# A change to a kernel

A Trainium2 kernel in raw Bass. Each change is traced through the code before it is run; then its result is given, and at the end why.

## The inputs

From the reference program:

~~~python
D_MODEL = 1024
BATCH = 1
SEQ = 512
DEPTH = 1
MEM_LEN = 256
RMS_EPS = 1e-6
RW_HEADS = 8
RW_HEAD_DIM = 64
RW_WIDTH = RW_HEADS * RW_HEAD_DIM
DECAY_LORA = 64
AAA_LORA = 64
LNX_EPS = 64e-5
L2_EPS = 1e-12
SW_HEADS = 8
SW_KV_HEADS = 2
SW_GROUP = SW_HEADS // SW_KV_HEADS
SW_HEAD_DIM = 64
SW_WIDTH = SW_HEADS * SW_HEAD_DIM
SW_KV_WIDTH = SW_KV_HEADS * SW_HEAD_DIM
WINDOW = 128
BLOCK = 128
ROPE_THETA = 10000.0
NEG_INF = -1e30
X_HEADS = 4
X_HEAD_DIM = 128
X_WIDTH = X_HEADS * X_HEAD_DIM
N_BRANCHES = 3
IN_SPLITS = (RW_WIDTH, RW_WIDTH, RW_WIDTH, DECAY_LORA, AAA_LORA, RW_WIDTH,
             SW_WIDTH, SW_KV_WIDTH, SW_KV_WIDTH, SW_WIDTH,
             X_WIDTH, X_WIDTH,
             N_BRANCHES * D_MODEL)
IN_WIDTH = sum(IN_SPLITS)
N_MEM = 256
A_HEADS = 8
HEAD_DIM = 64
A_WIDTH = A_HEADS * HEAD_DIM
IDX_HEADS = 4
IDX_DIM = 64
TOPK_MAX = 256
Q_BLOCK = 128
B_GROUPS = 8
B_WIDTH = D_MODEL - A_WIDTH
CONV_B_WIDTH = 31
MIX_WIDTH = A_WIDTH + B_WIDTH
D_FF = 2816
def setup_inputs(seed=0):
    out = dict(first_inputs(seed))
    for name, value in second_inputs(seed + 1).items():
        if name != "x":
            out[name + "_2"] = value
    return out
def setup_inputs(seed=0):
    import zlib
    import numpy as np
    out = dict(_drawn_inputs(seed))
    spreads = {}
    factors = {'mem_norm_g': 8.0,
     'w2': 3.443,
     'a0': 2.819,
     'k_k': 3.345,
     'lnx_g': 2.698,
     'lnx_b': 8.0,
     'q_norm_g': 8.0,
     'k_norm_g': 8.0,
     'sinks': 8.0,
     'xq_norm_g': 8.0,
     'xk_norm_g': 8.0,
     'norm_mix_g_2': 3.431,
     'conv_b_b_2': 3.574,
     'ln_b_g_2': 5.698,
     'ln_b_b_2': 7.142,
     'norm_cross_g_2': 8.0,
     'norm_mem_g_2': 8.0,
     'norm_ffn_g_2': 3.988,
     'ffn_conv_b_2': 6.032,
     'norm_final_g_2': 2.952}
    for name, (base, spread) in spreads.items():
        noise = np.random.default_rng([zlib.crc32(name.encode()), seed]).standard_normal(out[name].shape)
        drawn = base * np.exp(spread * noise) if base else spread * noise
        out[name] = __import__('jax').numpy.asarray(drawn.astype(out[name].dtype))
    for name, factor in factors.items():
        out[name] = (out[name] * factor).astype(out[name].dtype)
    return out
~~~

## The kernel

This version passes the check below. Parts that the changes do not touch are left out, as marked.

~~~python
import math
from contextlib import ExitStack
import numpy as np
import concourse.bass as bass
from concourse import mybir
P = 128
T = 512
NT = T // P
D = 1024
KD = D // P
M = 256
HD = 64
C = 64
RW = 4
FF = 2816 // P
TAPS, FTAPS = 31, 3
TOPK = min(256, T // 4)
SEL = NT - 1
RING = 4
PB = 8
MASKED = -1e30
TAKEN = -3.3e38
EXP_HALF = math.exp(-0.5)
LN_SHIFT = 30
TWO_PI = (6.28125, 1014.0 / 2 ** 19, 2 * math.pi - 6.28125 - 1014.0 / 2 ** 19)
ROUND = 1.5 * 2 ** 23
COLS = {}
# ... lines 28 to 35 left out
NCOLS = sum(n for _, n in COLS.values())
CST = {}
# ... lines 38 to 42 left out
NCST = sum(n for _, n in CST.values())
def constants():
    c = np.zeros((P, NCST), np.float32)
    def put(name, a):
        o, n = CST[name]
        c[:, o:o + n] = a.reshape(P, n)
# ... lines 49 to 54 left out
    def rotation(half):
        r = np.zeros((P, P))
        for m in range(P):
            d = m % HD
            if d < half:
                r[m + half, m] = -1
            elif d < 2 * half:
                r[m - half, m] = 1
        return r
# ... lines 64 to 83 left out
    after = np.where(col > row, MASKED, 0.0)
# ... lines 85 to 88 left out
class Signal:
    def __init__(self, sem):
        self.sem, self.n = sem, 0
    def inc(self, ins):
        ins.then_inc(self.sem, 1)
        self.n += 1
def build(nc, xt, memt, mem2t, weights, cols_d, cst_d, wa2_d, pos_d, pos2_d, out_d):
    f32 = mybir.dt.float32
    i32 = mybir.dt.int32
    ALU = mybir.AluOpType
    ACT = mybir.ActivationFunctionType
    AX = mybir.AxisListType.X
    ADD, SUB, MUL, MAX, MIN = ALU.add, ALU.subtract, ALU.mult, ALU.max, ALU.min
    with ExitStack() as ctx:
        def sb(name, shape, dt=f32):
            return ctx.enter_context(nc.sbuf_tensor(name, shape, dt))
        def signal(name):
            return Signal(ctx.enter_context(nc.semaphore(name)))
# ... lines 107 to 114 left out
        tmp = sb("tmp", [P, 4, T])
        small = sb("small", [P, 2, 16])
        ARENA = 31300
        arena = sb("arena", [P, ARENA])
        top = [0]
        def take(*shape):
            n = int(np.prod(shape))
            a = arena[:, top[0]:top[0] + n]
            top[0] += n
            assert top[0] <= ARENA, (top, shape)
            names = "abc"[:len(shape)]
            if len(shape) == 1:
                return a
            return a.rearrange(f"p ({' '.join(names)}) -> p {' '.join(names)}",
                               **{m: s for m, s in zip(names[1:], shape[1:])})
        ya, yb, yc = take(4, T), take(4, T), take(4, T)
        r, k, v = take(4, T), take(4, T), take(4, T)
        kk, bb = take(4, T), take(4, T)
# ... lines 133 to 139 left out
        S, Pr, PT = take(2, T), take(2, T), take(2, T)
# ... lines 141 to 144 left out
        E = [S[:, 0], S[:, 1], Pr[:, 0], Pr[:, 1], PT[:, 0], PT[:, 1]]
# ... lines 146 to 148 left out
        bT, kT, vT = take(T), take(T), take(T)
        aT = take(8, P)
        AB, AK, RB, RK = take(T), take(T), take(T), take(T)
        XX, XT, YT = take(T), take(T), take(T)
        ML = take(2, T)
        WU = take(4, P)
        MT, NN = take(2, 4 * HD), take(2, 4 * HD)
# ... lines 156 to 181 left out
        prod = take(FF, T)
        gpad = take(2, T + FTAPS - 1)
        upr, cv, thf = take(2, T), take(2, T), take(2, T)
        bank = [ctx.enter_context(nc.psum_tensor(f"bank{i}", [P, T], f32)) for i in range(8)]
        def col(name, i=0, n=1, of=cols):
            o, m = COLS[name]
            assert i + n <= m
            return of[:, o + i:o + i + n]
        def con(name, i=0, n=P):
            o, m = CST[name]
            return cst[:, o + i * n:o + (i + 1) * n]
        def tok(t, n=P):
            return slice(t * n, (t + 1) * n)
# ... lines 195 to 200 left out
        v_done, v_read = signal("vbank_done"), signal("vbank_read")
        a_done, a_read = signal("abank_done"), signal("abank_read")
        o_done, o_read = signal("obank_done"), signal("obank_read")
# ... lines 204 to 207 left out
        lora_ready, decay_ready, exps_ready, head_done, rk_ready = (signal(n) for n in (
            "lora_ready", "decay_ready", "exps_ready", "head_done", "rk_ready"))
        th_ready, silu_done = signal("th_ready"), signal("silu_done")
        rope_in, rope_done = signal("rope_in"), signal("rope_done")
        bias_ready, exp_done, p_ready, pt_ready = (signal(n) for n in ("bias_ready", "exp_done", "p_ready", "pt_ready"))
        tm_ready, gram_ready, ml_ready, ml_free, wu_ready, state_ready, y_ready = (signal(n) for n in (
            "tm_ready", "gram_ready", "ml_ready", "ml_free", "wu_ready", "state_ready", "y_ready"))
        inv_ready, mn_ready, av_ready = signal("inv_ready"), signal("mn_ready"), signal("av_ready")
        lnx_ready = signal("lnx_ready")
        merged_ready, gate_used = signal("merged_ready"), signal("gate_used")
        block1_done, glu_ready, glu_used, u_ready = (signal(n) for n in ("block1_done", "glu_ready", "glu_used", "u_ready"))
# ... lines 219 to 228 left out
        def stage(name, *kinds):
            start[name] = len(groups)
            groups.extend(kinds)
        A8, V8, V4 = ("act", KD), ("dve", KD), ("dve", 4)
        EARLY, LATE = (4, 5), (0, 1, 2, 3, 6, 7)
# ... lines 234 to 249 left out
        def reads(who, g):
            return sum(w == who for w, _ in groups[:g + 1])
        def through(stage_, n):
            done = 0
            while done < len(stage_) and 2 * n >= sum(b for _, b in stage_[:done + 1]):
                done += 1
            return done
        def stage_groups(name, after):
            return groups[start[name]:start[after]]
        RECUR = stage_groups("recurrence operands", "gates early")
        GEARLY = stage_groups("gates early", "gates late")
        OUTB = stage_groups("w_out_2 conv", "w_out_2")
        GLATE = stage_groups("gates late", "gates a")
        nblocks = sum(n for _, n in groups)
        assert nblocks == weights.shape[0] * PB, (nblocks, weights.shape)
        NPANEL = nblocks // PB
        last_user = []
        nb = 0
        for g, (_, n) in enumerate(groups):
# ... lines 269 to 287 left out
        def memory_jobs():
            jobs = []
            for hd in range(4):
                for j in range(2):
                    score = [[(xq[:, hd, tok(2 * j + u_)], km[:, hd, :])] for u_ in range(2)]
                    pv = [(lambda o: o[:, 0:2 * P],
                           [(vm[:, s, tok(hd)], lambda pt, s=s: pt[:, 2 * s * P:2 * (s + 1) * P]) for s in range(2)])]
                    dst = yc[:, hd, tok(j, 2 * P)]
                    jobs.append((M, P ** -0.5, score, None, None, pv, lambda o: o[:, 0:2 * P], dst, dst))
            return jobs
# ... lines 298 to 313 left out
        def cross_jobs():
            jobs = []
            for hd in range(4):
                for j in range(2):
                    score = [[(qc[:, 2 * hd + c, tok(2 * j + u_)], k2[:, 2 * hd + c, :]) for c in range(2)] for u_ in range(2)]
                    pv = [(lambda o, c=c: o[:, 2 * c * P:2 * (c + 1) * P],
                           [(v2[:, s, tok(2 * hd + c)], lambda pt, s=s: pt[:, 2 * s * P:2 * (s + 1) * P]) for s in range(2)])
                          for c in range(2)]
                    jobs.append((M, (2 * P) ** -0.5, score, None, None, pv,
                                 lambda o: o[:, :].rearrange("p (c t) -> p c t", c=2),
                                 oc[:, 2 * hd:2 * hd + 2, tok(j, 2 * P)], None))
            return jobs
        block = ctx.enter_context(nc.Block())
        @block.tensor
        def _(pe):
            mm = nc.tensor.matmul
            bufs = {"att": (S, Pr, PT), "sq": kk, "lo": sq}
            def slot(i):
                return bufs["lo"][:, i, :] if i < 4 else bufs["sq"][:, i - 4, :]
            def mean_square(i):
                return bufs["att"][i // 2][:, i % 2, :]
            state = {"block": 0, "group": 0, "v": 0, "a": 0, "o": 0, "sq": 0, "h": 0}
            def weight():
                b = state["block"]
                state["block"] += 1
                p = b // PB
                if b % PB == 0:
                    pe.wait_ge(panel_in[p % RING].sem, 16 * (p // RING + 1))
                return ring[:, p % RING, b % PB, :]
            def dense_bank():
                g = state["group"]
                if g >= 2:
                    who = groups[g - 2][0]
                    pe.wait_ge((dense_act if who == "act" else dense_dve).sem, reads(who, g - 2))
                return bank[g % 2]
            def end_group(last):
                dense_done.inc(last)
                state["group"] += 1
            def dense_pairs(srcs, n=T):
                o = dense_bank()
                for c, src in enumerate(srcs):
                    last = mm(o[:, 0:n], weight(), src, start=c == 0, stop=c == len(srcs) - 1)
                    if c == len(srcs) - 1:
                        end_group(last)
                    if c % 2:
                        yield
            def dense(src, kt=KD, n=T):
                for _ in dense_pairs([src[:, c, :] for c in range(kt)], n):
                    pass
            def dense_normed():
                o = dense_bank()
                for c in range(KD):
                    state["h"] += 1
                    pe.wait_ge(h_ready.sem, state["h"])
                    last = mm(o[:, :], weight(), h[:, c, :], start=c == 0, stop=c == KD - 1)
                end_group(last)
            def stream(list_of_srcs):
                for srcs in list_of_srcs:
                    yield from dense_pairs(srcs)
            def fill(work, pairs=1):
                for _ in range(pairs):
                    next(work, None)
            def finish(work):
                for _ in work:
                    pass
            def dense_tokens(src, tiles, n=P):
                o = dense_bank()
                w = [weight() for _ in range(KD)]
                for t in range(tiles):
                    for c in range(KD):
                        last = mm(o[:, t * n:(t + 1) * n], src[:, c, tok(t)], w[c][:, 0:n], start=c == 0, stop=c == KD - 1)
                end_group(last)
            def other_rows(last):
                pe_rows.inc(last)
                pe.wait_ge(pe_rows.sem, pe_rows.n)
            rings = {"v": (2, v_done, v_read), "a": (4, a_done, a_read), "o": (6, o_done, o_read)}
            def take_bank(kind):
                b0, done, read = rings[kind]
                n = state[kind]
                state[kind] += 1
                if n >= 2:
                    pe.wait_ge(read.sem, n - 1)
                return bank[b0 + n % 2]
            def norm_sums(ones, norms, tiles, n=T):
                for i in range(norms):
                    o = take_bank("a")
                    for c in range(tiles):
                        state["sq"] += 1
                        pe.wait_ge(sq_ready.sem, state["sq"])
                        s = slot(i * tiles + c)
                        last = mm(o[:, 0:n], ones, s[:, 0:n], start=c == 0, stop=c == tiles - 1)
                    a_done.inc(last)
            def single(kind, lhsT, rhs, n=T):
                o = take_bank(kind)
                rings[kind][1].inc(mm(o[:, 0:n], lhsT, rhs, start=True, stop=True))
            att = {"p": 0, "pt": 0}
            def attention(jobs, work=iter(()), rate=3):
                n = len(jobs)
                for i in range(n + 2):
# ... lines 413 to 422 left out
                    if 1 <= i <= n:
                        nk, _, score, *_ = jobs[i - 1]
                        U = len(score)
# ... lines 426 to 487 left out
            pe.wait_ge(lora_ready.sem, 1)
            pe.wait_ge(o_read.sem, state["o"])
            ybs, ycs = ([y[:, c, :] for c in range(4)] for y in (yb, yc))
            work = stream([hs, ybs, hs, ycs] * len(EARLY))
# ... lines 492 to 496 left out
                single("v", con("head_ones"), E[0])
            finish(work)
            work = stream([hs, ybs, hs, ycs] * len(LATE))
            n_gram = n_ml = n_inv = n_av = n_wu = n_mn = 0
            for t in range(NT):
                for src in (bb, kk, k, v):
                    pe.wait_ge(head_done.sem, 4)
                    o = take_bank("a")
                    for i in range(4):
                        last = nc.tensor.transpose(o[:, tok(i)], src[:, i, tok(t)], con("ident"))
                    a_done.inc(last)
                for hb in range(2):
                    heads = [(4 * hb + j, (4 * hb + j) // 2, 64 * (j % 2)) for j in range(4)]
                    for lhs, rhs in ((kk, bb), (bb, kk), (k, kk), (bb, r), (k, r)):
                        o = take_bank("v")
                        for j in (0, 2, 1, 3):
                            hd, i, p0 = heads[j]
                            if j == 1:
                                other_rows(last)
                            last = mm(o[:, tok(j)], lhs[p0:p0 + 64, i, tok(t)], rhs[p0:p0 + 64, i, tok(t)], start=True, stop=True)
                        v_done.inc(last)
                    n_gram += 3
                    pe.wait_ge(gram_ready.sem, n_gram - 1)
                    pe.wait_ge(tm_ready.sem, 4 * (t + 1))
                    o = take_bank("a")
                    for j, (hd, i, p0) in enumerate(heads):
                        last = mm(o[:, j * HD:(j + 1) * HD], AK[:, tok(j)], vT[:, tok(hd, HD)], start=True, stop=True)
                    a_done.inc(last)
                    for l in range(1, 6):
                        n_ml += 1
                        pe.wait_ge(ml_ready.sem, n_ml)
                        if l > 1:
                            pe.wait_ge(inv_ready.sem, n_inv)
                        o = take_bank("a")
                        for j in range(4):
                            last = mm(o[:, tok(j)], ML[:, n_ml % 2, tok(j)], XX[:, tok(j)], start=True, stop=True)
                        a_done.inc(last)
                        fill(work)
                        pe.wait_ge(y_ready.sem, n_ml)
                        if l < 5:
                            o = take_bank("v")
                            for j in range(4):
                                last = mm(o[:, tok(j)], XT[:, tok(j)], YT[:, tok(j)], start=True, stop=True)
                            v_done.inc(last)
                        o = take_bank("v")
                        for j in range(4):
                            last = mm(o[:, tok(j)], YT[:, tok(j)], XT[:, tok(j)], start=True, stop=True)
                        v_done.inc(last)
                        n_inv += 1
                        fill(work)
                    pe.wait_ge(inv_ready.sem, n_inv)
                    n_av += 1
                    pe.wait_ge(av_ready.sem, n_av)
                    o = take_bank("a")
                    for j, (hd, i, p0) in enumerate(heads):
                        last = mm(o[:, tok(j)], XT[:, tok(j)], aT[:, hd, :], start=True, stop=True)
                    a_done.inc(last)
                    n_wu += 1
                    pe.wait_ge(wu_ready.sem, n_wu)
                    pe.wait_ge(gram_ready.sem, 3 * n_wu)
                    o = take_bank("v")
                    for j, (hd, i, p0) in enumerate(heads):
                        last = mm(o[p0:p0 + 64, (j // 2) * P:(j // 2 + 1) * P], WU[:, j, 0:HD], RB[:, tok(j)], start=True, stop=True)
# ... lines 560 to 582 left out
                            mm(o[p0:p0 + 64, q0:q0 + HD], bT[cr, tok(hd, HD)], WU[cr, j, HD:P], start=True, stop=False)
                            last = mm(o[p0:p0 + 64, q0:q0 + HD], kT[cr, tok(hd, HD)], vT[cr, tok(hd, HD)], start=False, stop=True)
                    v_done.inc(last)
                pe.wait_ge(mn_ready.sem, 2 * (t + 1))
                for c in range(2):
                    cc = 2 * t + c
                    if cc == 0:
# ... lines 590 to 602 left out
                            last = mm(o[p0:p0 + 64, i * HD:(i + 1) * HD], MT[p0:p0 + 64, c, i * HD:(i + 1) * HD],
                                      s[p0:p0 + 64, i * HD:(i + 1) * HD], start=True, stop=True)
                        v_done.inc(last)
            finish(work)
            for i in range(4):
                pe.wait_ge(lnx_ready.sem, 1)
                single("v", con("head_ones"), rwy[:, i, :])
# ... lines 610 to 626 left out
            NA = 2 + 5 + 8 + 4 + 4
# ... lines 628 to 661 left out
            finish(work)
            pe.wait_ge(o_read.sem, state["o"])
            for j in range(8):
                dense(mix, 4)
# ... lines 666 to 670 left out
            attention(cross_jobs())
            pe.wait_ge(o_read.sem, state["o"])
            for j in range(8):
                dense(oc)
# ... lines 675 to 684 left out
        def _(act):
            fn = nc.scalar.activation
            bufs = {"att": (S, Pr, PT), "sq": kk, "lo": sq}
            def slot(i):
                return bufs["lo"][:, i, :] if i < 4 else bufs["sq"][:, i - 4, :]
            def mean_square(i):
                return bufs["att"][i // 2][:, i % 2, :]
            st = {"dense": 0, "a": 0, "norm": 0, "th": 0, "p": 0, "pt": 0, "gate": 0}
            mine = [g for g, (w, _) in enumerate(groups) if w == "act"]
            def do(ins, sig=act_chain):
                sig.inc(ins)
                act.wait_ge(sig.sem, sig.n)
            def dense_in():
                g = mine[st["dense"]]
                act.wait_ge(dense_done.sem, g + 1)
                st["dense"] += 1
                return bank[g % 2]
            def a_in():
                st["a"] += 1
                act.wait_ge(a_done.sem, st["a"])
                return bank[4 + (st["a"] - 1) % 2]
            def norms(srcs, tiles, ln_scale, eps, out_bias="zero", n=T, scales=None, refined=False, after=None):
                act.wait_ge(norm_applied.sem, st["norm"])
                for i, s in enumerate(srcs):
# ... lines 709 to 719 left out
                st["norm"] += cnt
            def silu_in(dst):
                o = dense_in()
                n = st["th"]
                if n >= 2:
                    act.wait_ge(silu_done.sem, n - 1)
                do(fn(dst, o[:, :], ACT.Copy, scale=0.5))
                do(fn(thz[:, n % 2], o[:, :], ACT.Tanh, scale=0.5), th_ready)
                dense_act_inc()
                st["th"] += 1
            def dense_act_inc():
                act.sem_inc(dense_act.sem, 1)
                dense_act.n += 1
            def copy_dense(dst, src, **kw):
                do(fn(dst, src, ACT.Copy, **kw), dense_act)
            def raw_tile(n):
                o = dense_in()
                if n >= 2:
                    act.wait_ge(raw_used.sem, n)
                do(fn(raw[:, n % 2, 1:T + 1], o[:, :], ACT.Copy), raw_ready)
                dense_act_inc()
            def gate():
                o = dense_in()
                n = st["gate"]
                st["gate"] += 1
                if n >= 2:
                    act.wait_ge(gate_used.sem, n - 1)
                do(fn(gt[n % 2], o[:, :], ACT.Tanh, scale=0.5), dense_act)
            def read_through(reading, stage_, pairs):
                while reading["done"] < through(stage_, pairs):
                    if stage_[reading["done"]][0] == "act":
                        reading["todo"].pop(0)()
                    reading["done"] += 1
            def attention(jobs, stage_=(), todo=(), rate=3):
                n = len(jobs)
                reading = {"done": 0, "todo": list(todo)}
                for i in range(n + 1):
# ... lines 757 to 769 left out
                    if i >= 1:
# ... lines 771 to 773 left out
                        if st["pt"] > 2:
                            act.wait_ge(o_done.sem, st["pt"] - 2)
                        w = len(score) * nk
                        do(fn(bufs["att"][2][:, (st["pt"] - 1) % 2, 0:w], o[:, 0:w], ACT.Copy), pt_ready)
                        a_read_inc()
                read_through(reading, stage_, 4 * len(stage_))
            def a_read_inc():
                act.sem_inc(a_read.sem, 1)
                a_read.n += 1
# ... lines 783 to 826 left out
            for i in range(4):
                if i:
                    act.wait_ge(head_done.sem, i)
                o = a_in()
                do(fn(E[0], o[:, :], ACT.Tanh, bias=col("w0", i, of=half), scale=0.5), decay_th)
# ... lines 832 to 841 left out
            read_through(reading, GEARLY, 24)
            act.wait_ge(head_done.sem, 4)
            reading = {"done": 0, "todo": [gate] * (2 * len(LATE))}
            level = 0
            act.wait_ge(o_read.sem, 24)
            for t in range(NT):
                if t:
                    act.wait_ge(mn_ready.sem, 2 * t)
                for dst in (bT, aT[:, :, 0:HD], kT, vT):
                    o = a_in()
                    src = o[:, :] if dst is not None and len(dst.shape) == 2 else o[:, :].rearrange("p (h d) -> p h d", h=8)
                    do(fn(dst, src, ACT.Copy), tm_ready)
                    a_read_inc()
                for hb in range(2):
                    o = a_in()
                    do(fn(aT[:, 4 * hb:4 * hb + 4, HD:P], o[:, 0:4 * HD].rearrange("p (h d) -> p h d", h=4), ACT.Copy), av_ready)
                    a_read_inc()
                    for l in range(1, 6):
                        o = a_in()
                        do(fn(YT, o[:, :], ACT.Copy), y_ready)
                        a_read_inc()
                        read_through(reading, GLATE, 2 * level)
                        level += 1
                    o = a_in()
                    if 2 * t + hb:
                        act.wait_ge(mn_ready.sem, 2 * t + hb)
                    do(fn(WU, o[:, :].rearrange("p (h d) -> p h d", h=4), ACT.Copy), wu_ready)
                    a_read_inc()
            read_through(reading, GLATE, 6 * 12)
            act.wait_ge(lnx_ready.sem, 5)
            bufs["lo"] = gn_sq
            norms([rwy[:, i, :] for i in range(4)], 1, 1.0 / HD, col("eps_lnx"))
# ... lines 874 to 935 left out
        def _(dve):
            V = nc.vector
            bufs = {"att": (S, Pr, PT), "sq": kk, "lo": sq}
            def slot(i):
                return bufs["lo"][:, i, :] if i < 4 else bufs["sq"][:, i - 4, :]
            def mean_square(i):
                return bufs["att"][i // 2][:, i % 2, :]
            st = {"dense": 0, "v": 0, "gate": 0, "o": 0, "rinv": 0, "att": 0, "exp": 0}
            mine = [g for g, (w, _) in enumerate(groups) if w == "dve"]
            def do(ins, sig=dve_chain):
                sig.inc(ins)
                dve.wait_ge(sig.sem, sig.n)
            def signal_now(sig):
                dve.sem_inc(sig.sem, 1)
                sig.n += 1
            def tt(out, a, b, op, sig=dve_chain):
                do(V.tensor_tensor(out, a, b, op), sig)
            def ts(out, a, s1, s2, o0, o1, sig=dve_chain):
                do(V.tensor_scalar(out, a, s1, s2, o0, o1), sig)
            def ts1(out, a, s1, o0, sig=dve_chain):
                do(V.tensor_scalar(out, a, s1, None, o0), sig)
            def stt(out, a, s, b, o0, o1, sig=dve_chain):
                do(V.scalar_tensor_tensor(out=out, in0=a, scalar=s, in1=b, op0=o0, op1=o1), sig)
            def copy(out, a, sig=dve_chain):
                do(V.tensor_copy(out, a), sig)
            def v_in():
                st["v"] += 1
                dve.wait_ge(v_done.sem, st["v"])
                return bank[2 + (st["v"] - 1) % 2]
            def dense_in():
                g = mine[st["dense"]]
                dve.wait_ge(dense_done.sem, g + 1)
                st["dense"] += 1
                return bank[g % 2]
            def gated(j, more):
                g = mine[st["dense"]]
                n = st["gate"]
                st["gate"] += 1
                dve.wait_ge(dense_act.sem, reads("act", g - 1))
                o = dense_in()
                stt(tmp[:, 2] if more else partial[j], gt[n % 2], 1.0, o[:, :], ADD, MUL, dense_dve)
                signal_now(gate_used)
                if more:
                    tt(partial[j], partial[j], tmp[:, 2], ADD)
            def read_through(reading, stage_, pairs):
                while reading["done"] < through(stage_, pairs):
                    f = reading["todo"].pop(0)
                    if f is not None:
                        f()
                    reading["done"] += 1
            def gated_todo(tiles):
                return [f for j in tiles for f in (None, lambda j=j: gated(j, False), None, lambda j=j: gated(j, True))]
            def rinv_in(i, n=T):
                st["rinv"] += 1
                dve.wait_ge(rinv_ready.sem, st["rinv"])
                return slot(i)[:, 0:n]
            def rinv_refined(i, n=T):
                y = rinv_in(i, n)
                t = tmp[:, 0, 0:n]
                tt(t, y, y, MUL)
                tt(t, t, mean_square(i)[:, 0:n], MUL)
                ts(t, t, -0.5, 1.5, MUL, ADD)
                tt(t, t, y, MUL)
                return t
            def angles(src, name, sig, which):
                dve.wait_ge(src.sem, 16)
                copy(tmp[:, 1], tmp[:, 0].bitcast(i32))
# ... lines 1003 to 1015 left out
            def apply_norm(g, n=T, tiles=KD, src=x, dst=h):
                ri = rinv_in(0, n)
                for i in range(tiles):
                    stt(dst[:, i, :], src[:, i, :], col(g, i), ri, MUL, MUL, h_ready if dst is h else dve_chain)
                signal_now(norm_applied)
            def rope(dst, src):
                tt(tmp[:, 0], src, trig[:, 1], MUL)
                o = v_in()
                tt(tmp[:, 1], o[:, :], trig[:, 0], MUL, v_read)
                tt(dst, tmp[:, 0], tmp[:, 1], ADD, rope_done)
            def rope_dup(dst):
                o = v_in()
                tt(tmp[:, 0], o[:, :], trig[:, 1], MUL, v_read)
                o = v_in()
                tt(tmp[:, 1], o[:, :], trig[:, 0], MUL, v_read)
                tt(dst, tmp[:, 0], tmp[:, 1], ADD, rope_done)
            def attention(jobs, stage_=(), todo=(), rate=3):
                n = len(jobs)
                reading = {"done": 0, "todo": list(todo)}
                for i in range(n + 2):
                    if i >= 1:
                        read_through(reading, stage_, rate * (i - 1))
                    if i < n:
                        nk, scale, score, mask, sinks, *_ = jobs[i]
                        U = len(score)
# ... lines 1041 to 1058 left out
                    if 1 <= i <= n:
                        nk, scale, score, mask, sinks, *_ = jobs[i - 1]
                        U = len(score)
# ... lines 1062 to 1071 left out
                    if i >= 2:
                        _, _, _, _, _, _, view, dst, gate = jobs[i - 2]
                        st["o"] += 1
                        dve.wait_ge(o_done.sem, st["o"])
                        o = view(bank[6 + (st["o"] - 1) % 2])
                        if gate is None:
# ... lines 1078 to 1110 left out
            def shifted(n):
                dve.wait_ge(raw_ready.sem, n + 1)
                cur, prev = raw[:, n % 2, 1:T + 1], raw[:, n % 2, 0:T]
                m, dst = (12, lwa) if n == 0 else [(4, k), (0, r), (8, v)][(n - 1) // 4]
                if n:
                    m, dst = m + (n - 1) % 4, dst[:, (n - 1) % 4, :]
                else:
                    dve.wait_ge(silu_done.sem, 12)
                tt(tmp[:, 2], prev, cur, SUB)
                stt(dst, tmp[:, 2], col("mu", m), cur, MUL, ADD, raw_used)
# ... lines 1121 to 1151 left out
                signal_now(head_done)
            read_through(reading, GEARLY, 24)
            reading = {"done": 0, "todo": gated_todo(LATE)}
            level = 0
            for t in range(NT):
                for hb in range(2):
                    j4 = "p (j t) -> p j t"
                    b4 = [P, 4, P]
                    if 2 * t + hb:
                        dve.wait_ge(wu_ready.sem, 2 * t + hb)
                    lev = con("level0").unsqueeze(1).broadcast_to(b4)
                    levT = con("levelT", 0).unsqueeze(1).broadcast_to(b4)
                    strict = con("strictT").unsqueeze(1).broadcast_to(b4)
                    incl = con("inclT").unsqueeze(1).broadcast_to(b4)
                    eye = con("ident").unsqueeze(1).broadcast_to(b4)
                    def f4(a):
                        return a.rearrange(j4, j=4)
                    o = v_in()
                    tt(f4(tmp[:, 0]), f4(o[:, :]), lev, MUL, v_read)
                    tt(f4(XX), f4(tmp[:, 0]), eye, ADD)
                    o = v_in()
                    tt(f4(tmp[:, 0]), f4(o[:, :]), levT, MUL)
                    if 2 * t + hb:
                        dve.wait_ge(ml_ready.sem, 5 * (2 * t + hb))
                    tt(f4(AB), f4(o[:, :]), strict, MUL, v_read)
                    tt(f4(XT), f4(tmp[:, 0]), eye, ADD, gram_ready)
                    o = v_in()
                    tt(f4(AK), f4(o[:, :]), strict, MUL, v_read)
                    signal_now(gram_ready)
                    o = v_in()
                    tt(f4(RB), f4(o[:, :]), incl, MUL, v_read)
                    o = v_in()
                    tt(f4(RK), f4(o[:, :]), incl, MUL, v_read)
                    signal_now(gram_ready)
                    for l in range(1, 6):
                        if l < 5:
                            o = v_in()
                            tt(XX, XX, o[:, :], ADD, v_read)
                        o = v_in()
                        tt(XT, XT, o[:, :], ADD, v_read)
                        signal_now(inv_ready)
                        read_through(reading, GLATE, 2 * level)
                        level += 1
                    rs = r[:, 2 * hb:2 * hb + 2, tok(t)]
                    o = v_in()
                    tt(rs, rs, o[:, 0:2 * P].rearrange("p (i t) -> p i t", i=2), ADD, v_read)
# ... lines 1198 to 1204 left out
                    o = v_in()
                    copy(NN[:, :, 2 * hb * HD:2 * (hb + 1) * HD], o[:, 0:4 * HD].rearrange("p (c d) -> p c d", c=2), v_read)
                    signal_now(mn_ready)
                for c in range(2):
                    cc = 2 * t + c
                    src = NN[:, c]
                    if cc:
# ... lines 1212 to 1239 left out
            def add_tile(j, s=1.0):
                o = dense_in()
                stt(x[:, j, :], o[:, :], s, x[:, j, :], MUL, ADD, dense_dve)
            def add_dense(s=1.0):
                for j in range(KD):
                    add_tile(j, s)
# ... lines 1246 to 1327 left out
        def _(pool):
            G = nc.gpsimd
            def do(ins, sig=pool_chain):
                sig.inc(ins)
                pool.wait_ge(sig.sem, sig.n)
# ... lines 1333 to 1356 left out
        def _(sp):
            for i in range(4):
                sp.dma_start(x[:, 2 * i:2 * i + 2, :], xt[:, 2 * i:2 * i + 2, :]).then_inc(x_in[i].sem, 16)
            for p in range(NPANEL):
                if p >= RING:
                    sp.wait_ge(dense_done.sem, last_user[p - RING])
                sp.dma_start(ring[:, p % RING], weights[p]).then_inc(panel_in[p % RING].sem, 16)
            for i in range(KD):
                sp.wait_ge(x_final.sem, i + 1)
                sp.dma_start(out_d[:, i, :], h[:, i, :]).then_inc(out_done.sem, 16)
            sp.wait_ge(out_done.sem, 16 * KD)
def kernel(**inputs):
# ... lines 1369 to 1371 left out
    def tiles(m):
        return np.ascontiguousarray(m.T.reshape(-1, P, m.shape[0]).transpose(1, 0, 2))
    def blocks(w, order=None):
        k, n = w.shape
        b = w.reshape(k // P, P, n // P, P).transpose(2, 0, 1, 3)
        return b if order is None else b[order]
# ... lines 1378 to 1403 left out
    def put(name, v):
        o, n = COLS[name]
        cols[:, o:o + n] = v
    def per_feature(v):
        return v.reshape(-1, P).T
# ... lines 1409 to 1412 left out
    for name, src in (("q_g", "q_norm_g"), ("k_g", "k_norm_g")):
        put(name, np.tile(a[src][0], 2)[:, None])
# ... lines 1415 to 1438 left out
    aps = [nc.dram_tensor(n, v.shape, mybir.dt.from_np(v.dtype), kind="ExternalInput").ap() for n, v in arrays.items()]
    out = nc.dram_tensor("out", (P, KD, T), mybir.dt.float32, kind="ExternalOutput").ap()
# ... lines 1441 to 1444 left out
~~~

## The check

Each version is built for the chip and then run in the instruction-level simulator with its race detector on. The run must end, and the outputs must be finite and agree with the reference within bounds. A version can fail by a data race, a semaphore race, a deadlock, NaN or inf, wrong values, a read of memory that it has not written, or a refusal by the build. The simulator fills memory that was never written with NaN and refuses most reads of bytes that still belong to an earlier tile. The race detector takes semaphore waits and drains, with what follows from them, as order. Queue order serves between TensorE's matmuls and transposes, except in the row-tile case below; on another engine it does not order a compute instruction's write after an earlier compute instruction's read, whatever the distance. It also counts as data races, when nothing orders them, two engines on one PSUM bank and 32-partition quadrant, reads included; two matmuls from different row tiles of one tiling mode into one bank and quadrant; and two Pool instructions in which different Q7 cores both read or both write the same 16 partitions, the cores being counted from each operand's start partition. A wait on an engine's compute instruction covers its earlier compute instructions. Most reads of SBUF or PSUM bytes last written under another tensor's name are refused, padding included.

## Change 1, to the kernel above

~~~diff
--- before.py
+++ after.py
@@ -182,7 +182,11 @@
         prod = take(FF, T)
         gpad = take(2, T + FTAPS - 1)
         upr, cv, thf = take(2, T), take(2, T), take(2, T)
-        bank = [ctx.enter_context(nc.psum_tensor(f"bank{i}", [P, T], f32)) for i in range(8)]
+        bank = [ctx.enter_context(nc.psum_tensor(f"bank{i}", [P, T], f32)) for i in range(2)]
+        vpair = ctx.enter_context(nc.psum_tensor("vpair", [P, 2, T], f32))
+        apair = [ctx.enter_context(nc.psum_tensor(f"abank{i}", [P, T], f32)) for i in range(2)]
+        opair = ctx.enter_context(nc.psum_tensor("opair", [P, 2, T], f32))
+        bank += [vpair[:, 0, :], vpair[:, 1, :], *apair, opair[:, 0, :], opair[:, 1, :]]
         def col(name, i=0, n=1, of=cols):
             o, m = COLS[name]
             assert i + n <= m
@@ -212,7 +216,8 @@
         bias_ready, exp_done, p_ready, pt_ready = (signal(n) for n in ("bias_ready", "exp_done", "p_ready", "pt_ready"))
         tm_ready, gram_ready, ml_ready, ml_free, wu_ready, state_ready, y_ready = (signal(n) for n in (
             "tm_ready", "gram_ready", "ml_ready", "ml_free", "wu_ready", "state_ready", "y_ready"))
-        inv_ready, mn_ready, av_ready = signal("inv_ready"), signal("mn_ready"), signal("av_ready")
+        xx_ready, xt_ready = signal("xx_ready"), signal("xt_ready")
+        mn_ready, av_ready = signal("mn_ready"), signal("av_ready")
         lnx_ready = signal("lnx_ready")
         merged_ready, gate_used = signal("merged_ready"), signal("gate_used")
         block1_done, glu_ready, glu_used, u_ready = (signal(n) for n in ("block1_done", "glu_ready", "glu_used", "u_ready"))
@@ -394,6 +399,13 @@
                 if n >= 2:
                     pe.wait_ge(read.sem, n - 1)
                 return bank[b0 + n % 2]
+            def take_pair(kind):
+                _, _, read = rings[kind]
+                n = state[kind]
+                state[kind] += 2
+                if n:
+                    pe.wait_ge(read.sem, n)
+                return vpair if kind == "v" else opair
             def norm_sums(ones, norms, tiles, n=T):
                 for i in range(norms):
                     o = take_bank("a")
@@ -497,42 +509,53 @@
                 single("v", con("head_ones"), E[0])
             finish(work)
             work = stream([hs, ybs, hs, ycs] * len(LATE))
-            n_gram = n_ml = n_inv = n_av = n_wu = n_mn = 0
+            n_ml = n_xx = 0
+            pe.wait_ge(head_done.sem, 4)
             for t in range(NT):
-                for src in (bb, kk, k, v):
-                    pe.wait_ge(head_done.sem, 4)
-                    o = take_bank("a")
-                    for i in range(4):
-                        last = nc.tensor.transpose(o[:, tok(i)], src[:, i, tok(t)], con("ident"))
-                    a_done.inc(last)
                 for hb in range(2):
+                    it = 2 * t + hb
                     heads = [(4 * hb + j, (4 * hb + j) // 2, 64 * (j % 2)) for j in range(4)]
-                    for lhs, rhs in ((kk, bb), (bb, kk), (k, kk), (bb, r), (k, r)):
-                        o = take_bank("v")
-                        for j in (0, 2, 1, 3):
-                            hd, i, p0 = heads[j]
-                            if j == 1:
-                                other_rows(last)
-                            last = mm(o[:, tok(j)], lhs[p0:p0 + 64, i, tok(t)], rhs[p0:p0 + 64, i, tok(t)], start=True, stop=True)
+                    def gram(o, slot_, lhs, rhs):
+                        done = []
+                        for j, (hd, i, p0) in enumerate(heads):
+                            at = (2 * slot_ + j // 2) * P
+                            done.append(mm(o[:, j % 2, at:at + P], lhs[p0:p0 + 64, i, tok(t)], rhs[p0:p0 + 64, i, tok(t)],
+                                           start=True, stop=True))
+                        return done[2:]
+                    o = take_pair("v")
+                    gram(o, 0, bb, kk)
+                    for last in gram(o, 1, kk, bb):
                         v_done.inc(last)
-                    n_gram += 3
-                    pe.wait_ge(gram_ready.sem, n_gram - 1)
-                    pe.wait_ge(tm_ready.sem, 4 * (t + 1))
-                    o = take_bank("a")
-                    for j, (hd, i, p0) in enumerate(heads):
-                        last = mm(o[:, j * HD:(j + 1) * HD], AK[:, tok(j)], vT[:, tok(hd, HD)], start=True, stop=True)
-                    a_done.inc(last)
+                    o = take_pair("o")
+                    gram(o, 0, k, kk)
+                    for last in gram(o, 1, bb, r):
+                        o_done.inc(last)
+                    fill(work)
+                    if hb == 0:
+                        for src in (bb, kk, k, v):
+                            o = take_bank("a")
+                            for i in range(4):
+                                last = nc.tensor.transpose(o[:, tok(i)], src[:, i, tok(t)], con("ident"))
+                            a_done.inc(last)
                     for l in range(1, 6):
                         n_ml += 1
                         pe.wait_ge(ml_ready.sem, n_ml)
-                        if l > 1:
-                            pe.wait_ge(inv_ready.sem, n_inv)
+                        pe.wait_ge(xx_ready.sem, n_xx + 1)
+                        n_xx += 1
                         o = take_bank("a")
                         for j in range(4):
                             last = mm(o[:, tok(j)], ML[:, n_ml % 2, tok(j)], XX[:, tok(j)], start=True, stop=True)
                         a_done.inc(last)
                         fill(work)
+                        if l == 1:
+                            pe.wait_ge(gram_ready.sem, 3 * it + 2)
+                            pe.wait_ge(tm_ready.sem, 4 * (t + 1))
+                            o = take_bank("a")
+                            for j, (hd, i, p0) in enumerate(heads):
+                                last = mm(o[:, j * HD:(j + 1) * HD], AK[:, tok(j)], vT[:, tok(hd, HD)], start=True, stop=True)
+                            a_done.inc(last)
                         pe.wait_ge(y_ready.sem, n_ml)
+                        pe.wait_ge(xt_ready.sem, n_ml)
                         if l < 5:
                             o = take_bank("v")
                             for j in range(4):
@@ -542,18 +565,19 @@
                         for j in range(4):
                             last = mm(o[:, tok(j)], YT[:, tok(j)], XT[:, tok(j)], start=True, stop=True)
                         v_done.inc(last)
-                        n_inv += 1
-                        fill(work)
-                    pe.wait_ge(inv_ready.sem, n_inv)
-                    n_av += 1
-                    pe.wait_ge(av_ready.sem, n_av)
+                        if l == 1:
+                            o = take_pair("o")
+                            for last in gram(o, 0, k, r):
+                                o_done.inc(last)
+                    pe.wait_ge(xt_ready.sem, n_ml + it + 1)
+                    pe.wait_ge(av_ready.sem, it + 1)
                     o = take_bank("a")
                     for j, (hd, i, p0) in enumerate(heads):
                         last = mm(o[:, tok(j)], XT[:, tok(j)], aT[:, hd, :], start=True, stop=True)
                     a_done.inc(last)
-                    n_wu += 1
-                    pe.wait_ge(wu_ready.sem, n_wu)
-                    pe.wait_ge(gram_ready.sem, 3 * n_wu)
+                    fill(work)
+                    pe.wait_ge(wu_ready.sem, it + 1)
+                    pe.wait_ge(gram_ready.sem, 3 * it + 3)
                     o = take_bank("v")
                     for j, (hd, i, p0) in enumerate(heads):
                         last = mm(o[p0:p0 + 64, (j // 2) * P:(j // 2 + 1) * P], WU[:, j, 0:HD], RB[:, tok(j)], start=True, stop=True)
@@ -583,6 +607,7 @@
                             mm(o[p0:p0 + 64, q0:q0 + HD], bT[cr, tok(hd, HD)], WU[cr, j, HD:P], start=True, stop=False)
                             last = mm(o[p0:p0 + 64, q0:q0 + HD], kT[cr, tok(hd, HD)], vT[cr, tok(hd, HD)], start=False, stop=True)
                     v_done.inc(last)
+                    fill(work, 2 - hb)
                 pe.wait_ge(mn_ready.sem, 2 * (t + 1))
                 for c in range(2):
                     cc = 2 * t + c
@@ -603,6 +628,8 @@
                             last = mm(o[p0:p0 + 64, i * HD:(i + 1) * HD], MT[p0:p0 + 64, c, i * HD:(i + 1) * HD],
                                       s[p0:p0 + 64, i * HD:(i + 1) * HD], start=True, stop=True)
                         v_done.inc(last)
+                    if c == 0:
+                        fill(work)
             finish(work)
             for i in range(4):
                 pe.wait_ge(lnx_ready.sem, 1)
@@ -842,31 +869,33 @@
             read_through(reading, GEARLY, 24)
             act.wait_ge(head_done.sem, 4)
             reading = {"done": 0, "todo": [gate] * (2 * len(LATE))}
-            level = 0
             act.wait_ge(o_read.sem, 24)
             for t in range(NT):
-                if t:
-                    act.wait_ge(mn_ready.sem, 2 * t)
-                for dst in (bT, aT[:, :, 0:HD], kT, vT):
-                    o = a_in()
-                    src = o[:, :] if dst is not None and len(dst.shape) == 2 else o[:, :].rearrange("p (h d) -> p h d", h=8)
-                    do(fn(dst, src, ACT.Copy), tm_ready)
-                    a_read_inc()
                 for hb in range(2):
-                    o = a_in()
-                    do(fn(aT[:, 4 * hb:4 * hb + 4, HD:P], o[:, 0:4 * HD].rearrange("p (h d) -> p h d", h=4), ACT.Copy), av_ready)
-                    a_read_inc()
+                    it = 2 * t + hb
+                    if hb == 0:
+                        if t:
+                            act.wait_ge(mn_ready.sem, 2 * t)
+                        for dst in (bT, aT[:, :, 0:HD], kT, vT):
+                            o = a_in()
+                            src = o[:, :] if len(dst.shape) == 2 else o[:, :].rearrange("p (h d) -> p h d", h=8)
+                            do(fn(dst, src, ACT.Copy), tm_ready)
+                            a_read_inc()
                     for l in range(1, 6):
                         o = a_in()
                         do(fn(YT, o[:, :], ACT.Copy), y_ready)
                         a_read_inc()
-                        read_through(reading, GLATE, 2 * level)
-                        level += 1
+                        if l == 1:
+                            o = a_in()
+                            do(fn(aT[:, 4 * hb:4 * hb + 4, HD:P], o[:, 0:4 * HD].rearrange("p (h d) -> p h d", h=4), ACT.Copy), av_ready)
+                            a_read_inc()
+                        read_through(reading, GLATE, 9 * it + l)
                     o = a_in()
-                    if 2 * t + hb:
-                        act.wait_ge(mn_ready.sem, 2 * t + hb)
+                    if it:
+                        act.wait_ge(mn_ready.sem, it)
                     do(fn(WU, o[:, :].rearrange("p (h d) -> p h d", h=4), ACT.Copy), wu_ready)
                     a_read_inc()
+                    read_through(reading, GLATE, 9 * it + 6)
             read_through(reading, GLATE, 6 * 12)
             act.wait_ge(lnx_ready.sem, 5)
             bufs["lo"] = gn_sq
@@ -1152,46 +1181,54 @@
                 signal_now(head_done)
             read_through(reading, GEARLY, 24)
             reading = {"done": 0, "todo": gated_todo(LATE)}
-            level = 0
+            b22 = [P, 2, 2, P]
+            def mask4(a):
+                return a.unsqueeze(1).unsqueeze(1).broadcast_to(b22)
+            def f4(a):
+                return a.rearrange("p (j b t) -> p b j t", j=2, b=2)
+            def product(o, slot_):
+                return o[:, :, 2 * slot_ * P:2 * (slot_ + 1) * P].rearrange("p b (j t) -> p b j t", j=2)
+            def v_pair():
+                st["v"] += 2
+                dve.wait_ge(v_done.sem, st["v"])
+                return vpair
+            def o_pair():
+                st["o"] += 2
+                dve.wait_ge(o_done.sem, st["o"])
+                return opair
+            eye, strict, incl = (mask4(con(n)) for n in ("ident", "strictT", "inclT"))
             for t in range(NT):
                 for hb in range(2):
-                    j4 = "p (j t) -> p j t"
-                    b4 = [P, 4, P]
-                    if 2 * t + hb:
-                        dve.wait_ge(wu_ready.sem, 2 * t + hb)
-                    lev = con("level0").unsqueeze(1).broadcast_to(b4)
-                    levT = con("levelT", 0).unsqueeze(1).broadcast_to(b4)
-                    strict = con("strictT").unsqueeze(1).broadcast_to(b4)
-                    incl = con("inclT").unsqueeze(1).broadcast_to(b4)
-                    eye = con("ident").unsqueeze(1).broadcast_to(b4)
-                    def f4(a):
-                        return a.rearrange(j4, j=4)
-                    o = v_in()
-                    tt(f4(tmp[:, 0]), f4(o[:, :]), lev, MUL, v_read)
-                    tt(f4(XX), f4(tmp[:, 0]), eye, ADD)
-                    o = v_in()
-                    tt(f4(tmp[:, 0]), f4(o[:, :]), levT, MUL)
-                    if 2 * t + hb:
-                        dve.wait_ge(ml_ready.sem, 5 * (2 * t + hb))
-                    tt(f4(AB), f4(o[:, :]), strict, MUL, v_read)
-                    tt(f4(XT), f4(tmp[:, 0]), eye, ADD, gram_ready)
-                    o = v_in()
-                    tt(f4(AK), f4(o[:, :]), strict, MUL, v_read)
-                    signal_now(gram_ready)
-                    o = v_in()
-                    tt(f4(RB), f4(o[:, :]), incl, MUL, v_read)
-                    o = v_in()
-                    tt(f4(RK), f4(o[:, :]), incl, MUL, v_read)
-                    signal_now(gram_ready)
+                    it = 2 * t + hb
+                    o = v_pair()
+                    if it:
+                        dve.wait_ge(ml_ready.sem, 5 * it)
+                    tt(f4(AB), product(o, 0), strict, MUL, gram_ready)
+                    if it:
+                        dve.wait_ge(wu_ready.sem, it)
+                    tt(f4(tmp[:, 0]), product(o, 1), mask4(con("level0")), MUL)
+                    tt(f4(XX), f4(tmp[:, 0]), eye, ADD, xx_ready)
+                    tt(f4(tmp[:, 0]), product(o, 0), mask4(con("levelT", 0)), MUL, v_read)
+                    signal_now(v_read)
+                    tt(f4(XT), f4(tmp[:, 0]), eye, ADD, xt_ready)
+                    o = o_pair()
+                    tt(f4(AK), product(o, 0), strict, MUL, gram_ready)
+                    tt(f4(RB), product(o, 1), incl, MUL, o_read)
+                    signal_now(o_read)
                     for l in range(1, 6):
                         if l < 5:
                             o = v_in()
-                            tt(XX, XX, o[:, :], ADD, v_read)
+                            tt(XX, XX, o[:, :], ADD, xx_ready)
+                            signal_now(v_read)
                         o = v_in()
-                        tt(XT, XT, o[:, :], ADD, v_read)
-                        signal_now(inv_ready)
-                        read_through(reading, GLATE, 2 * level)
-                        level += 1
+                        tt(XT, XT, o[:, :], ADD, xt_ready)
+                        signal_now(v_read)
+                        if l == 1:
+                            o = o_pair()
+                            tt(f4(RK), product(o, 0), incl, MUL, gram_ready)
+                            signal_now(o_read)
+                            signal_now(o_read)
+                        read_through(reading, GLATE, 9 * it + l + 1)
                     rs = r[:, 2 * hb:2 * hb + 2, tok(t)]
                     o = v_in()
                     tt(rs, rs, o[:, 0:2 * P].rearrange("p (i t) -> p i t", i=2), ADD, v_read)
@@ -1205,6 +1242,7 @@
                     o = v_in()
                     copy(NN[:, :, 2 * hb * HD:2 * (hb + 1) * HD], o[:, 0:4 * HD].rearrange("p (c d) -> p c d", c=2), v_read)
                     signal_now(mn_ready)
+                    read_through(reading, GLATE, 9 * it + 7)
                 for c in range(2):
                     cc = 2 * t + c
                     src = NN[:, c]
~~~

### Trace

**Step 1. The hunks in order.**
- PSUM: `bank[2..3]` become views of `vpair`, `bank[6..7]` views of `opair`. Banks 0, 1, 4 and 5 stay single tensors.
- Signals: `inv_ready` is replaced by `xx_ready` and `xt_ready`.
- `take_pair` is added on the tensor queue. It advances `state[kind]` by 2 and waits for all earlier reads.
- Tensor recurrence: Gram products go two to a pair of banks, heads split over the banks by `j % 2`. Transposes follow the Gram products, AK·vT moves into level 1, (k, r) follows level 1, and the `fill(work)` calls move.
- `fill(work, 2 - hb)` is added after each half, and one fill at `c == 0`.
- Scalar queue: the `aT` copy moves after `YT` of level 1. `read_through` targets become `9 * it + l` and `9 * it + 6`.
- Vector queue: masks use four-dimensional views, `v_pair` and `o_pair` appear, the tick counts change, and `read_through` targets become `9 * it + l + 1` and `9 * it + 7`.

**Step 2. PSUM pairs and row tiles.** Does a Gram product put two row tiles in one bank? `o[:, j % 2, at:at + P]` sends j = 0, 2 (p0 = 0) to the first bank and j = 1, 3 (p0 = 64) to the second. Slot 0 fills columns 0–255, slot 1 fills 256–511. Each output is 128 fp32 in one 2 KiB bank, so each row tile keeps its own bank. An earlier user is out too: `take_pair` waits `read.sem >= n`. The vector operand takes one PSUM input with three free dimensions and one SBUF mask, which the Trainium skill's PSUM page permits (at most one tensor input from PSUM). Closed.

**Step 3. Pair counters.** `return done[2:]` gives two increments per pair, from the last matmul of each bank. The vector side adds 2 and waits for both. Reads: `tt(..., levT, MUL, v_read)` then `signal_now(v_read)` makes 2; RB's `o_read` plus one `signal_now` makes 2; RK's two `signal_now` make 2. Each first tick comes only after the last access to the pair, since `do` waits. Parity is kept by steps of 2. Closed.

**Step 4. Buffers rewritten in the next half.** XX, XT, AK: the vector queue waits `wu_ready >= it` first. That copy waited on XT·aT, which follows every matmul on XX, XT and AK of the half. AB waits for `ml_ready >= 5 * it`. RB and RK of the next half come after `o_pair`, whose Gram products are queued behind the previous half's RB and RK reads. `gram_ready` still rises AB, AK, RK = 3 per half, as `3 * it + 2` and `3 * it + 3` require. The Pool lines are left out, but AB is still covered by the first tick of a half.

**Step 5. Side effect on `o_done`.** The recurrence now adds 4 × 8 = 32 to it, while `act.wait_ge(o_done.sem, st["pt"] - 2)` counts attention jobs only. In later attentions that wait passes at once. Is PT then overwritten early? The scalar copy also waits `a_done` for its own transposes. By the loop shape (`range(n + 2)`, `jobs[i - 1]`) those would be queued an iteration after the PV product that used the slot, and the Trainium skill's TensorE page has matmuls completing in program order. The attention body is partly left out, so this is left as probably harmless.

**Step 6. The order on bank pair "a".** Tensor order per half: transposes (hb = 0), ML·XX of level 1, AK·vT, ML·XX of levels 2–5, XT·aT. Scalar order: transposes, YT, aT, YT four times, WU. The sequence agrees. But the fills stand between these, and they have waits of their own.

**Step 7. How the late gates are cut.** `stream([hs, ybs, hs, ycs] * len(LATE))` runs groups of 8, 4, 8, 4 blocks, that is 4, 2, 4, 2 pairs: 12 pairs per tile and 72 in all, matching `6 * 12`. Ends in pairs: g0 (scalar) 4, g1 (vector) 6, g2 10, g3 12, g4 (scalar) 16, g5 (vector) 18, g6 22. A group's first fill calls `dense_bank`, which waits for the reader of group g-2. So g2 starts at fill 7 and needs g0 read; g4 at 13 needs g2; g6 at fill 19 needs g4, ended at 16, read by the scalar engine.

**Step 8. First trips.** Fills in it = 0: one after the Gram products, five in the levels, one after XT·aT, two at the end: 9. Fill 7 needs g0. The scalar queue reads it at level 4, target `0 + 4`, before XT·aT. Fine. In it = 1 the first fill is 10, levels 11–15. Fill 11 (g3) needs g1, which the vector queue reads at level 5 of it = 0 (target 6). Fill 13 (g4) needs g2, ended at 10, read by the scalar queue at level 1, target 10. Fill 17 (g5) needs g3, ended at 12, read by the vector queue at level 2, target `9 + 2 + 1`. All progress.

**Step 9. The middle trip, it = 2 (t = 1, hb = 0).** The last scalar target in it = 1 is `9 * 1 + 6 = 15`, and `through` of 15 does not include g4, which ends at 16. The next scalar call is in it = 2 at level 1 with target 19. Before it stand the transposes' `a_in`, YT's `a_in` and, inside `if l == 1`, the `aT` `a_in`.

Which fill of it = 2 is number 19? The `c == 0` fill of t = 0 lies behind `if cc == 0:`, whose body is left out.
- If that trip reaches the fill, t = 0 issues 18, and fill 19 is the one after it = 2's Gram products, before the transposes. The tensor queue waits for the scalar read of g4; the scalar queue waits in `a_in` for the transposes, queued behind that fill.
- If that trip skips it, t = 0 issues 17, fill 18 follows the Gram products, and fill 19 is the one in level 1 after ML·XX and before AK·vT. The scalar queue copies YT, then waits in `a_in` for AK·vT, queued behind fill 19. Its `read_through` comes only after.

Can anything else release it? `dense_act` for g4 comes only from `gate()`, popped by the scalar `read_through`. The vector target 16 after it = 1 pops only a `None` for g4. The wait `pe.wait_ge(dense_act.sem, reads("act", g-2))` cannot be met. Both readings close a cycle.

**Step 10. Remaining places.** `r` is updated by `tt(rs, rs, ...)` after the RB product, which is queued behind (k, r), so that Gram product reads the old values. `head_done >= 4` is waited for once ahead of the loop, enough for a rising count.

**Step 11. Weighing.** The cycle at pair 19 between tensor and scalar queues does not depend on timing, nor on the hidden branch. It is met in the third half of the recurrence, before any later attention. Pair counts, row tiles and buffer reuse before that point close. The forecast is a deadlock.

Verdict before the run: it deadlocks (chance of passing: 4 in 100).

### Result

The version failed with a data race.

~~~text
RaceCondition: Single-core race (core 0)
READ(arena) without proper synchronization with prior op WRITE(arena) which is DVE instruction #453, but this READ is only synchronized with DVE instructions through #452.
Prior Instruction I-8236 : DVE TensorTensor wait:S[vbank_done]>=55 out=[dt.float32@arena_set+25600:[[31300, 128], [1, 512]]] in=[dt.float32@arena_set+25600:[[31300, 128], [1, 512]], dt.float32@vpair_set:[[1024, 128], [1, 512]]] op=AluOpType.add  update:S[xt_ready]++1
Current Instruction I-1368 :  PE Matmult wait:S[vbank_read]>=54 out=[dt.float32@vpair_set+512:[[1024, 128], [1, 128]]] in=[dt.float32@arena_set+26112:[[31300, 128], [1, 128]], dt.float32@arena_set+25600:[[31300, 128], [1, 128]]] start_tensor_calc=True stop_tensor_calc=True tile_size=(128, 128) tile_position=(0, 0) 
~~~

## Trying a fix

The PE matmul reads XT (`arena` 25600) ordered only through DVE #452. Its `vbank_read` wait does not cover DVE #453, the preceding `tt(XT, XT, o[:, :], ADD, xt_ready)`. DVE ticks `xt_ready` six times a half: once for the initial XT, then five levels. Level l therefore needs `6 * it + l`, but change 1's `pe.wait_ge(xt_ready.sem, n_ml)` asks `5 * it + l`. This is exact at `it = 0` and one short at `it = 1`; level 1 is covered there by `gram_ready`, level 2 is bare. The wait needs `+ it`, as the wait after the levels has; `xx_ready` ticks five times and is right. Steps 7 to 9's cycle stands behind it: fill 19 needs the gate ended at pair 16, but ACT's last target is 15. Fill 16 precedes the `wu_ready` wait, so target `9 * it + 7` is reachable.

~~~diff
--- before.py
+++ after.py
@@ -556,5 +556,5 @@
                             a_done.inc(last)
                         pe.wait_ge(y_ready.sem, n_ml)
-                        pe.wait_ge(xt_ready.sem, n_ml)
+                        pe.wait_ge(xt_ready.sem, n_ml + it)
                         if l < 5:
                             o = take_bank("v")
@@ -896,5 +896,5 @@
                     do(fn(WU, o[:, :].rearrange("p (h d) -> p h d", h=4), ACT.Copy), wu_ready)
                     a_read_inc()
-                    read_through(reading, GLATE, 9 * it + 6)
+                    read_through(reading, GLATE, 9 * it + 7)
             read_through(reading, GLATE, 6 * 12)
             act.wait_ge(lnx_ready.sem, 5)
~~~

The wait becomes `6 * it + l`, which DVE reaches before the matmul needs it. The ACT target 16, 34 and 52 after WU releases fills 19, 37 and 55, whether or not the `cc == 0` trip skips its fill; the gate two before is used by then, so `gate_used` holds. Left-out Pool waits and the shifted `o_done` count in later attention remain the risk. A pass is more likely than not. Chance of passing: 80 in 100.

The patched version passed the check.

The run confirms that the patched version completes and agrees with the reference, with no race reported; it was not run on a chip. The `n_ml + it` wait cures the race and adds no order beyond the handover. The target `9 * it + 7` breaks the traced deadlock, but neither hunk was tested alone, so the deadlock is proven by the code's arithmetic and not by a run. Every part of the change stays.

## Why change 1 failed

The rule that decides the race is arithmetic: a wait that alone orders a read after a write must count all ticks up to that write, the initial one of each half included. A short count does no harm where another wait covers the write, as `gram_ready` does at level 1. The old kernel had one `inv_ready` tick per level, signalled after the XT add, and waited for `n_inv`, so nothing drifted between halves.

The rule for the cycle behind it is that two queues must not each stand in a wait whose release lies further on in the other. The old kernel kept two fills and a target of `2 * level` to each level, and its scalar queue met no extra `a_in` inside level 1.

A chip is exposed to the race too: the Trainium skill's architecture overview says engines run in parallel and only semaphores order them, so XT could be read before the add lands. Whether it would on a given run is not shown.

The trace in hindsight. No step counted `xt_ready` against its level wait. Step 4 looked at XX and XT only as buffers rewritten in the next half, which `wu_ready` does order; it did not look at the handover from one level to the next, although the nearby `pe.wait_ge(xt_ready.sem, n_ml + it + 1)` shows the extra tick per half. Putting it = 1, l = 2 into the level wait gives 7, against a tick 8 for the level-1 add.

Step 11's claim that "buffer reuse before that point" closes was therefore false. The race lies in the second half, ahead of the third half where step 9 put its deadlock.

Step 9's arithmetic stands on recount: target 15 does not include g4, which ends at pair 16, and fill 19 needs it read. No run showed that deadlock, since the race stopped the failing version first. The patched version does not have it: after WU of it = 1 the scalar target is 16, so g4 is read before fill 19 under both of step 9's readings.

To carry over. When one semaphore is split into several, count each new signal's increments per loop trip, initial ones included, and compare every wait at the second trip, since a missing per-trip tick is invisible on the first.
